# A change to a kernel

A Trainium2 kernel in raw Bass. Each change is traced through the code before it is run; then its result is given, and at the end why.

## The inputs

From the reference program:

~~~python
D_MODEL = 1024
BATCH = 1
SEQ = 256
DEPTH = 1
D_MIX = D_MODEL
SC_WIDTH = D_MIX // 4
SC_GROUPS = 4
SC_KERNEL = 3
GDN_WIDTH = D_MIX // 2
GDN_HEADS = 4
GDN_HEAD_DIM = GDN_WIDTH // GDN_HEADS
GDN_CONV = 4
GDN_CHUNK = 64
SB_WIDTH = D_MIX - SC_WIDTH - GDN_WIDTH
SB_HEADS = 4
SB_HEAD_DIM = SB_WIDTH // SB_HEADS
SB_BLOCK = 128
D_FF = 256 * ((8 * D_MODEL // 3 + 255) // 256)
FFN_CONV = 3
NORM_EPS = 1e-6
SPLIT_SIZES = (SC_WIDTH, SC_WIDTH, SC_WIDTH,
               GDN_WIDTH, GDN_WIDTH, GDN_WIDTH, GDN_WIDTH, GDN_HEADS, GDN_HEADS,
               SB_WIDTH, SB_WIDTH, SB_WIDTH)
D_IN_PROJ = 3 * SC_WIDTH + 4 * GDN_WIDTH + 2 * GDN_HEADS + 3 * SB_WIDTH
HEAD_DIM = 64
N_DIFF_HEADS = D_MODEL // 256
DIFF_WIDTH = N_DIFF_HEADS * 2 * HEAD_DIM
N_NAT_HEADS = D_MODEL // 128
NAT_WIDTH = N_NAT_HEADS * HEAD_DIM
MIX_WIDTH = DIFF_WIDTH + NAT_WIDTH
GRID_W = 64
NAT_KH_MAX = 8
NAT_KW = 16
Q_BLOCK = 128
N_EXPERTS = 32
TOP_K = 4
D_FF_EXPERT = D_MODEL
MOE_BLOCK = 128
def setup_inputs(seed=0):
    out = dict(first_inputs(seed))
    for name, value in second_inputs(seed + 1).items():
        if name != "x":
            out[name + "_2"] = value
    return out
def setup_inputs(seed=0):
    import zlib
    import numpy as np
    out = dict(_drawn_inputs(seed))
    spreads = {}
    factors = {'g_post_mix_2': 2.681,
     'lam_k2_2': 8.0,
     'g_subln_2': 2.942,
     'nat_rpb_2': 5.052,
     'g_post_ffn_2': 8.0,
     'b1_2': 8.0,
     'b2_2': 8.0}
    for name, (base, spread) in spreads.items():
        noise = np.random.default_rng([zlib.crc32(name.encode()), seed]).standard_normal(out[name].shape)
        drawn = base * np.exp(spread * noise) if base else spread * noise
        out[name] = __import__('jax').numpy.asarray(drawn.astype(out[name].dtype))
    for name, factor in factors.items():
        out[name] = (out[name] * factor).astype(out[name].dtype)
    return out
~~~

## The kernel

This version passes the check below. Parts that the changes do not touch are left out, as marked.

~~~python
from contextlib import ExitStack
import numpy as np
import concourse.bass as bass
from concourse import mybir
F32 = mybir.dt.float32
I32 = mybir.dt.int32
BF16 = mybir.dt.bfloat16
F32R = mybir.dt.float32r
ALU = mybir.AluOpType
ACT = mybir.ActivationFunctionType
AX_X = mybir.AxisListType.X
P = 128
# ... lines 13 to 15 left out
T = L // P
# ... lines 17 to 21 left out
NE = 32
# ... lines 23 to 26 left out
NPIECE = 4096
PIN, PADA, PMO, PUP, PDN, PIN2, POUT = 7, 12, 2, 11, 6, 6, 2
N_OF = {}
# ... lines 30 to 37 left out
NSLOT1, NLOW, NSLOT = 4, 8, 10
NPMAX = 64
CO, _at = {}, 0
for _n, _w in (("ident", P), ("ones", P), ("slot", P), ("before", P), ("count", NPMAX),
# ... lines 42 to 54 left out
def first_block_and_moe(nc, consts, vecs, stream, bada, rows, natb, w1, w2, b1, b2, x, out):
    ctx = ExitStack()
    with ctx:
# ... lines 58 to 64 left out
        def S(name):
            if name not in sems:
                sems[name] = ctx.enter_context(nc.semaphore(name))
            return sems[name]
        NORMS = [1, 2, "f", 3, "m", 4, "e"]
        SQUARES = dict(zip(NORMS, np.cumsum([T, T, T, T, 4, T, 4]).tolist()))
        STEPS = dict(
            pe_step=("ab ab_sum gcol gb kk krow xi_t vrow qsum at uw b0 a12 qq13 qq2 s2 o0 s3 o modc0 modc1 modc2 lams yd_turned lg pos posrow pmt cum pp"),
# ... lines 73 to 98 left out
        X = three(at(base, 2048), T)
        XN = three(at(base + 2048, 2048), T)
# ... lines 101 to 114 left out
        ident, ones, before, after = const("ident"), const("ones"), const("before"), const("after")
# ... lines 116 to 129 left out
        ssq, mean, rstd = small(4), small(2), small(2)
# ... lines 131 to 155 left out
        SB_AT = (2048, 0)
        MO_BANKS = (2, 3, 0, 1)
        ADA_BANK = (6, 7, 7)
        MODR = [at(base + 3584, 512), at(WORK + 5632, 512), at(EX + 4096, 512)]
        UC = W(6)
        UC2 = W(7)
        DQ, DK, NQ, NK, DV, NV = (W(i) for i in range(6))
        NB = at(EX, 4096)
        SC = [W(6, 512), at(WORK + 6 * 1024 + 512, 512)]
        PA = [W(7, 512), at(WORK + 7 * 1024 + 512, 512)]
        PT = [at(base + 2048, 512), at(base + 2560, 512)]
        DO = at(base + 3072, 1024)
        DSQ = at(BC, 256)
        YN = [at(BC + 512, 256), at(BC + 768, 256)]
        def r32(name, off, n):
            return nc.alloc_sbuf_tensor_at(name, [P, n], F32R, offset=mem_at + 4 * off)[:, :]
        HI = [r32(f"w_hi{i}", WORK + 8192 + NPIECE * i, NPIECE) for i in range(2)]
        LO = [r32(f"w_lo{s}", NPIECE * s, NPIECE) for s in range(NSLOT1)]
        XHI, XLO = three(r32("x_hi", base + 6144, 2048), KC), three(r32("x_lo", base + 4096, 2048), KC)
        GTHI, GTLO = r32("gt_hi", WORK, 22 * L), r32("gt_lo", EX, 22 * L)
        MO_YHI, MO_YLO = three(r32("mo_y_hi", WORK + 4096, 2048), KC), XLO
        OUT_YHI, OUT_YLO = XLO, XHI
        OUT_HI = (HI[0], LO[0])
        OUT_BANKS = (5, 6, 4, 0)
        WAB = three(r32("ab_w", EX + 256, 128), KC)
        SPLIT = [N_OF[part, j] for part, count in (("inp", PIN), ("up", PUP), ("dn", PDN), ("in2", PIN2)) for j in range(count)]
        def slot_of(n):
            s = n % NSLOT
            return ring[:, s, :] if s < NLOW else at((base + 4096, CST + NLASTING)[s - NLOW], NPIECE)
        B1P = at(EX + 4608, 1024).bitcast(BF16)
        B1 = at(EX, 2048)
        B1PARTS = 5
        tmp = [EX, EX + 4608]
        def temp(n):
            tmp[0] += n
            assert tmp[0] <= tmp[1]
            return at(tmp[0] - n, n)
        LG, MASK, EE, GATE, PM = (three(temp(64), T) for _ in range(5))
        LX, MR = three(temp(80), T), three(temp(80), T)
        V8, IR = three(temp(16), T), three(temp(16), T)
        GSUM, CNR, CCE, CCI = temp(2), temp(1), temp(1), temp(1)
        KEY, C32, RANK, POS = temp(1), temp(1), temp(2), temp(1)
        LAST = temp(NE)
        KEYS, ABOVE, PERM = temp(NE), three(temp(2 * NE), 2), temp(NE)
        OH, RM = temp(NPMAX), temp(NPMAX)
        PP, GP = three(temp(T * NPMAX), T), three(temp(T * NPMAX), T)
        B2 = at(tmp[0], 1024)
        GLU, LIN, SIG, HID, AT = (temp(256) for _ in range(5))
        YS, GS, XG = temp(256), temp(256), three(temp(256), 2)
        SEL, SG, SGT = three(temp(T * CAP), T), three(temp(256), T), temp(256)
        OHB = temp(CAP // 2).bitcast(BF16)
        PMT, GTT = temp(256), temp(256)
        passes = ctx.enter_context(nc.sbuf_tensor("passes", [1, 72 + 2 * NE], I32))
        H2R = XN
        slot_base = [len([n for n in range(NSTREAM) if n % NSLOT1 == s]) if s < NSLOT1 else 0 for s in range(NSLOT)]
        ESTEP = 5
# ... lines 212 to 217 stand in the diff
        I_UP = SPLIT.index(N_OF["up", 0])
        def wait_hi(eng, i, past_up=None):
            past_up = i > I_UP if past_up is None else past_up
            if not past_up and i in (0, I_UP):
                eng.wait_ge(S("hi_dve"), (0, I_UP).index(i) + 1)
            else:
                eng.wait_ge(S("hi_act"), i - 1 if past_up else i)
        IN_ORDER, X_ORDER = (0, 1, 2, 3), (0, 2, 1, 3)
        UPEEL = 3
        assert (PUP - UPEEL) % NSLOT1 == 0
        assert all(N_OF["up", j] + NSLOT1 == N_OF["up", j + NSLOT1] for j in range(UPEEL, PUP - NSLOT1))
        def piece(eng, n):
            eng.wait_ge(S(f"slot{n % NSLOT1}_loaded"), 16 * taken(n))
            return ring[:, n % NSLOT1, :]
        def used(n):
            part, j = PIECE_OF[n]
            if part in ("inp", "in2"):
                return S({"inp": "proj", "in2": "proj2"}[part]), 2 * j + 2
            if part in ("ada", "up"):
                return S(part), j + 1
            if (part, j) in (("mo", 1), ("dn", PDN - 1), ("out", 1)):
                return S({"mo": "mo_done", "dn": "down_done", "out": "out_done"}[part]), 4
            return S({"mo": "mo_k", "dn": "down_k", "out": "out_k"}[part]), (j + 1 if part == "dn" else 1)
        @block.sync
        def _(sp):
            sp.dma_start(at(base, 2048), x).then_inc(S("x_in"), 16)
            sp.dma_start(at(CST, NCONST), consts).then_inc(S("const_in"), 16)
            sp.dma_start(at(VEC, NVEC), vecs).then_inc(S("vec_in"), 16)
            def load(n):
                if n >= NSLOT1:
                    sp.wait_ge(*used(n - NSLOT1))
                sp.dma_start(ring[:, n % NSLOT1, :], stream[n]).then_inc(S(f"slot{n % NSLOT1}_loaded"), 16)
            for j in range(5):
                load(N_OF["inp", j])
            sp.wait_ge(S("xT"), 4)
            sp.dma_start(MODR[0], bada[:, 0:512]).then_inc(S("bada_in"), 16)
            for piece_ in (("inp", 5), ("inp", 6), ("ada", 0), ("mo", 0), ("ada", 1), ("mo", 1), ("ada", 2), ("ada", 3), ("ada", 4),
                           ("ada", 5), ("ada", 6), ("ada", 7)):
                load(N_OF[piece_])
            sp.wait_ge(S("sb_y"), 2)
            sp.dma_start(at(BC, 3072), rows).then_inc(S("rows_in"), 16)
            load(N_OF["up", 0])
            sp.dma_start(MODR[1], bada[:, 512:1024]).then_inc(S("bada_in"), 16)
            for j in range(1, PUP):
                load(N_OF["up", j])
            for piece_ in (("dn", 0), ("dn", 1), ("dn", 2), ("dn", 3), ("in2", 0), ("dn", 4), ("dn", 5), ("ada", 8), ("ada", 9), ("ada", 10)):
                load(N_OF[piece_])
            sp.dma_start(MODR[2], bada[:, 1024:1536]).then_inc(S("bada_in"), 16)
            for piece_ in (("ada", 11), ("in2", 1), ("in2", 2)):
                load(N_OF[piece_])
            sp.dma_start(NB, natb).then_inc(S("natb_in"), 16)
            for piece_ in (("out", 0), ("in2", 3), ("in2", 4), ("in2", 5), ("out", 1)):
                load(N_OF[piece_])
            def expert_piece(e, n):
                r = n % 6
                src = w1[bass.ds(4 * e + r, 1)] if r < 4 else w2[bass.ds(2 * e + r - 4, 1)]
                sp.dma_start(slot_of(n), src.rearrange("a p n -> (a p) n"))\
                  .then_inc(S(f"slot{n % NSLOT}_loaded"), 16)
            sp.wait_ge(*used(N_OF["in2", 5]))
            expert_piece(0, 2)
            expert_piece(1, 7)
            sp.wait_ge(S("sc_in"), 16)
            for part in range(3):
                sp.dma_start(B1[NE * part:NE * part + NE, :], b1).then_inc(S("b1_in"), 16)
            expert_piece(0, 4)
            sp.wait_ge(*used(N_OF["out", 0]))
            expert_piece(0, 1)
            expert_piece(1, 6)
            sp.wait_ge(S("nat_ov"), 4)
            expert_piece(0, 5)
# ... lines 288 to 294 stand in the diff
            expert_piece(NLOW // 6, NLOW)
            sp.wait_ge(*step("pp"))
            expert_piece((NLOW + 1) // 6, NLOW + 1)
            sp.wait_ge(*step("cum_in"))
            def expert_in_turn(i, n):
                return sp.value_load(passes[0:1, bass.ds(72 + ESTEP * i + n // 6, 1)], min_val=0, max_val=NE - 1)
            def last_pass(i, n):
                return sp.value_load(passes[0:1, bass.ds(72 + NE + ESTEP * i + n // 6, 1)], min_val=0, max_val=NPMAX - 1)
            def released(last, n):
                r = n % 6
                if r == 3:
                    sp.wait_ge(S("w1"), last + 1)
                elif r == 5:
                    sp.wait_ge(S("w2"), last + 1)
                else:
                    sp.wait_ge(S("wused"), 4 * last + min(r, 3) + 1)
            with sp.Fori(0, NTURN) as i:
                for j in range(EPIECES):
                    if j % 6 == 0:
                        last = last_pass(i, j)
                    if j == 0 or (NSLOT + j) % 6 == 0:
                        e = expert_in_turn(i, NSLOT + j)
                    released(last, j)
                    expert_piece(e, NSLOT + j)
            for n in range(NSLOT + NTURN * EPIECES, NE * 6):
                if n == NSLOT + NTURN * EPIECES or (n - NSLOT) % 6 == 0:
                    last = last_pass(0, n - NSLOT)
# ... lines 322 to 332 stand in the diff
            if i == 1:
                pe.wait_ge(S("const_in"), 16)
            for k in range(KC):
                for t in range(T):
                    o = 512 * (k // 2) + 256 * (k % 2) + 128 * t
                    last = nc.tensor.transpose(flat[:, o:o + 128], XN[:, t, 128 * k:128 * k + 128], ident)
                if k % 2:
                    last.then_inc(S("xT"), 1)
        def hT_ready(pe, i):
            pe.wait_ge(S("hT_dve"), 2 * (i - 2))
            pe.wait_ge(S("hT_act"), 2 * (i - 2))
        def out_hi(j, t, k0, k1):
            pe, wh = nc.tensor, OUT_HI[j]
            pe.wait_ge(S(f"out_w_hi{j}"), 1)
            for k in range(k0, k1):
                if j == 1:
                    pe.wait_ge(S("nat_lo"), k + 1)
                for y in (OUT_YHI, OUT_YLO):
                    for h in range(2):
                        o = 1024 * k + 512 * h
                        last = pe.matmul(bank(OUT_BANKS[2 * t + h]), y[:, 4 * j + k, 128 * t:128 * t + 128], wh[:, o:o + 512],
                                         start=(j == 0 and k == 0 and y is OUT_YHI), stop=False)
            return last
        def out_lo(j, t):
            pe, wl = nc.tensor, LO[N_OF["out", j] % NSLOT1]
            pe.wait_ge(S(f"out_w_lo{j}"), 1)
            for h in range(2):
                for k in range(4):
                    o = 1024 * k + 512 * h
                    last = pe.matmul(bank(OUT_BANKS[2 * t + h]), OUT_YHI[:, 4 * j + k, 128 * t:128 * t + 128], wl[:, o:o + 512],
                                     start=False, stop=(j == 1 and k == 3))
                if j == 1:
                    last.then_inc(S("out_done"), 1)
            return last
        def split_columns(i, slot, hi, regions, norm=None, past_up=None):
            first = [len(regions) == 2 or j % 2 == 0 for j in range(len(regions))]
            wh, wl = three(hi, KC), three(slot, KC)
            xh, xl = XHI, XLO
            def one(o, cols, t, w, x, **flags):
                if t is None:
                    return nc.tensor.matmul(o, w[:, k, cols], x[:, k, :], **flags)
                return nc.tensor.matmul(o, x[:, k, 128 * t:128 * t + 128], w[:, k, cols], **flags)
            wait_hi(nc.tensor, i, past_up)
            for j, (o, cols, t) in enumerate(regions):
                for k in range(KC):
                    if norm is not None and j == 0 and k % 2 == 0:
                        nc.tensor.wait_ge(S("x_split"), 4 * (norm - 1) + (X_ORDER if norm == 3 else IN_ORDER)[k // 2] + 1)
                    one(o, cols, t, wh, xh, start=(k == 0 and first[j]), stop=False, skip_group_check=True)
                    last = one(o, cols, t, wh, xl, start=False, stop=False, skip_group_check=True)
            last.then_inc(S("hi_used"), 1)
            nc.tensor.wait_ge(S("lo_ready"), i + 1)
            lasts = []
            for o, cols, t in regions:
                for k in range(KC):
# ... lines 387 to 389 left out
        def in_regions(j):
            made = []
            for g in (2 * j, 2 * j + 1):
                a0 = 256 * (g % 2)
                for c in range(2):
                    o = flat[:, 512 * (g % 4) + 256 * c:512 * (g % 4) + 256 * c + 256]
                    if g in (8, 9, 10):
                        made.append((o, slice(a0, a0 + 256), c))
                    else:
                        made.append((o, slice(a0 + 128 * c, a0 + 128 * c + 128), None))
# ... lines 400 to 405 left out
        def group_free(g):
            if g in (4, 5, 6, 7, 8, 9):
                nc.tensor.wait_ge(S("gconv_done"), g - 3)
            elif g >= 10:
# ... lines 410 to 431 left out
        def chunk(m, b):
            t, h = divmod(m, NH)
            return slice(L * h + P * t + GCH * b, L * h + P * t + GCH * b + GCH)
        def tile(b, m):
            return slice(GCH * b, GCH * b + GCH), slice(GCH * m, GCH * m + GCH)
        @block.tensor
        def _(pe):
# ... lines 439 to 468 left out
            last.then_inc(*signal("kk"))
# ... lines 470 to 564 left out
            lower, upper = slice(0, GCH), slice(GCH, P)
            def feat(m):
                return slice(P * m, P * m + P)
# ... lines 568 to 623 left out
            def sb_scores(hp):
                for i in range(2):
                    r, o = slice(64 * i, 64 * i + 64), SB_AT[hp] + 512 * i
# ... lines 627 to 655 left out
            def ada(j):
                g = j // 4
                wp = piece(pe, N_OF["ada", j]).rearrange("p (k c) -> p k c", k=2)
                for i in range(2):
                    k = 2 * (j % 4) + i
                    for q in range(4):
                        last = mm(bank(ADA_BANK[g])[32 * q:32 * q + 32], silc[:, k:k + 1].broadcast_to([P, 32]),
                                  wp[:, i, 512 * q:512 * q + 512], start=(k == 0), stop=(k == KC - 1))
# ... lines 664 to 723 left out
            def up(j, i, slot, hi, norm=None, past_up=None):
                o = 512 * (4 + 2 * (j % 2))
                regions = [(flat[:, o + 256 * c:o + 256 * c + 256], slice(128 * c, 128 * c + 128), None) for c in range(4)]
                split_columns(i, slot, hi, regions, norm, past_up)[-1].then_inc(S("up"), 1)
# ... lines 728 to 772 left out
            def in2_regions(j):
                made = []
                for g in (2 * j, 2 * j + 1):
                    b, a0 = 4 + g % 3, 256 * (g % 2)
                    if j in (2, 5):
                        made.append((g, bank(b), slice(0, 512), g % 2, True, True))
                    else:
                        made += [(g, flat[:, 512 * b + 256 * c:512 * b + 256 * c + 256], slice(a0 + 128 * c, a0 + 128 * c + 128),
# ... lines 781 to 816 left out
            def score_pair(u):
# ... lines 818 to 821 left out
                for t in range(T):
                    for i in range(2):
                        r = slice(64 * i, 64 * i + 64)
# ... lines 825 to 961 left out
                mm(flat[0:32, 2624:2625], MASK[:, t, :], ones[:, 0:1], start=(t == 0), stop=(t == T - 1))
            for t in range(T):
                last = mm(flat[0:32, 2625:2625 + NE], ones[:, 0:32], MASK[:, t, :], start=(t == 0), stop=(t == T - 1))
            last.then_inc(*signal("pos"))
            keep_busy(7, 2)
            pe.wait_ge(*step("cnr"))
            mm(flat[0:32, 3072:3104], POS[0:32].broadcast_to([32, 32]), ident[0:32, 0:32], start=True, stop=True)
            mm(flat[0:32, 3104:3136], CNR[0:32].broadcast_to([32, 32]), ident[0:32, 0:32], start=True, stop=True)\
              .then_inc(*signal("posrow"))
            pe.wait_ge(S("gate"), 2)
            for i, a in enumerate((PM, GATE)):
                for t in range(T):
                    o = 3584 + 256 * i + 128 * t
                    last = nc.tensor.transpose(flat[0:32, o:o + 128], a[:, t, :], ident)
            last.then_inc(*signal("pmt"))
            pe.wait_ge(*step("perm"))
            mm(flat[0:1, 3136:3168], CCE[0:32], PERM[0:32], start=True, stop=True)
            mm(flat[0:1, 3168:3200], CNR[0:32], PERM[0:32], start=True, stop=True)
            mm(flat[0:1, 3200:3232], const("rank")[0:32, NE + 1:NE + 2], PERM[0:32], start=True, stop=True)
            mm(flat[0:1, 3232:3233], CNR[0:32], ones[0:32, 0:1], start=True, stop=True).then_inc(*signal("cum"))
            keep_busy(4, 2)
            pe.wait_ge(S("pmt_in"), 1)
            pe.wait_ge(S("oh"), 2)
            for t in range(T):
                o = 2048 + NPMAX * t
                mm(flat[:, o:o + NPMAX], PMT[0:32, 128 * t:128 * t + 128], OH[0:32], start=True, stop=False)
                mm(flat[:, o:o + NPMAX], ones[0:32, :], RM[0:32], start=False, stop=True)
            for t in range(T):
                o = 2048 + 128 + NPMAX * t
                last = mm(flat[:, o:o + NPMAX], GTT[0:32, 128 * t:128 * t + 128], OH[0:32], start=True, stop=True)
            last.then_inc(*signal("pp"))
            pe.wait_ge(S("h2r_in"), 2)
            pe.wait_ge(S("b_in"), 16)
            pe.wait_ge(S("b1_parts"), B1PARTS)
            for t in range(T):
                for h in range(2):
                    mm(bank(2 * t + h), GTT[0:32, 128 * t:128 * t + 128], B2[0:32, 512 * h:512 * h + 512],
                       start=True, stop=False, skip_group_check=True)
            def gather():
                for t in range(T):
                    for q in range(4):
                        last = mm(flat[32 * q:32 * q + 32, 3072:3328], SEL[:, t, :], H2R[:, t, 256 * q:256 * q + 256],
                                  start=(t == 0), stop=(t == T - 1))
                last.then_inc(S("g"), 1)
            def gather_transpose():
                for b in range(2):
                    last = nc.tensor.transpose(flat[:, 3584 + 128 * b:3584 + 128 * b + 128], GS[:, 128 * b:128 * b + 128], ident)
                last.then_inc(S("h"), 1)
            def scatter(turn, signal):
                for q, t in ((0, turn), (2, turn), (1, 1 - turn), (3, 1 - turn)):
                    r = slice(32 * q, 32 * q + 32)
                    o = 1024 * t + 256 * q
                    last = mm(flat[:, o:o + 256], SGT[r, 128 * t:128 * t + 128], YS[r, :], start=False, stop=False,
                              skip_group_check=True)
# ... lines 1016 to 1023 stand in the diff
                                      start=(kk == 0 and b == 0), stop=(kk == 3 and b == 1))
                        if kk == 0 and b == 0:
                            for q in range(4):
                                mm(flat[32 * q:32 * q + 32, 2048:2560], OHB[0:3 * NE, :], B1P[0:3 * NE, 512 * q:512 * q + 512],
                                   start=False, stop=False)
                    if kk < 3:
                        last.then_inc(S("wused"), 1)
                last.then_inc(S("w1"), 1)
            def down1(loaded):
                for c in range(KC):
                    if c % 4 == 0:
                        wp = loaded(4 + c // 4)
                    for q in range(4):
                        last = mm(flat[32 * q:32 * q + 32, 3072:3328],
                                  AT[:, 128 * (c % 2) + 32 * (c // 2):128 * (c % 2) + 32 * (c // 2) + 32],
                                  wp[:, 1024 * (c % 4) + 256 * q:1024 * (c % 4) + 256 * q + 256],
                                  start=(c == 0), stop=(c == KC - 1))
                    if c == 3:
                        last.then_inc(S("wused"), 1)
                last.then_inc(S("w2"), 1)
            def one_pass(p, loaded):
                pe.wait_ge(S("xg"), p + 1)
                pe.wait_ge(S("ohb"), p + 1)
                pe.wait_ge(S("sgt_in"), p + 1)
                up1(loaded)
                pe.wait_ge(S("y_in"), p + 1)
                scatter(0, "scat_a")
                pe.wait_ge(S("sel"), p + 2)
                gather()
                pe.wait_ge(S("act"), p + 1)
                for b in range(2):
                    last = nc.tensor.transpose(flat[:, 2560 + 128 * b:2560 + 128 * b + 128], HID[:, 128 * b:128 * b + 128], ident)
                last.then_inc(S("at"), 1)
                pe.wait_ge(S("scat_a"), p + 1)
                scatter(1, "scat")
                pe.wait_ge(S("sg"), p + 1)
                for t in range(T):
                    last = nc.tensor.transpose(flat[:, 2048 + 128 * t:2048 + 128 * t + 128], SG[:, t, :], ident)
                last.then_inc(S("sgtp"), 1)
                pe.wait_ge(S("g_in"), p + 2)
                gather_transpose()
                pe.wait_ge(S("at_in"), p + 1)
                down1(loaded)
            pe.wait_ge(S("sel"), 1)
            pe.wait_ge(*step("cum_in"))
            gather()
            pe.wait_ge(S("g_in"), 1)
# ... lines 1071 to 1079 stand in the diff
                turns = pe.value_load(passes[0:1, j + NE:j + NE + 1], min_val=1, max_val=L // CAP)
                with pe.Fori(0, turns) as r:
                    one_pass(first + r, loaded)
            n_passes = pe.value_load(passes[0:1, 64:65], min_val=NE, max_val=NPMAX - 1)
            pe.wait_ge(S("y_in"), n_passes + 1)
            pe.wait_ge(S("sgt_in"), n_passes + 1)
            scatter(0, "scat_a")
            pe.wait_ge(S("scat_a"), n_passes + 1)
            scatter(1, "scat")
        def linked(eng, name):
            n = [0]
            def link(ins):
                n[0] += 1
                ins.then_inc(S(name), 1)
                eng.wait_ge(S(name), n[0])
            return link
        def table_of(func, to=1):
            nc.scalar.activation(warm[:, to:to + 1], warm[:, 0:1], func)
        def act_square(i):
            a = nc.scalar
            if i == 1:
# ... lines 1101 to 1107 stand in the diff
            act_square(i)
            a.wait_ge(S("rinv"), NORMS.index(i) + 1)
            a.activation(rstd, mean, ACT.Sqrt).then_inc(S("rstd"), 1)
            a.wait_ge(S("vec_in"), 16)
        def act_x_hi(i, scale):
            a = nc.scalar
            act_rstd(i)
            for b in range(4):
                a.wait_ge(S("xT"), 4 * (i - 1) + b + 1)
                for k in (2 * b, 2 * b + 1):
                    last = a.activation(XHI[:, k, :], flat[:, 256 * k:256 * k + 256], ACT.Copy, scale=scale[:, k:k + 1])
                last.then_inc(S("x_hi"), 1)
        def act_norm(i, scale, shift):
            a = nc.scalar
            act_rstd(i)
            for b in (1, 3):
                a.wait_ge(S("xT"), 4 * (i - 1) + b + 1)
                for k in (2 * b, 2 * b + 1):
                    last = a.activation(HT[:, k, :], flat[:, 256 * k:256 * k + 256], ACT.Identity,
                                        bias=shift[:, k:k + 1], scale=scale[:, k:k + 1])
                last.then_inc(S("hT_act"), 1)
        def w_hi(eng, i):
            n = SPLIT[i]
            slot = piece(eng, n)
            if i >= 2:
                eng.wait_ge(S("hi_used"), i - 1)
                eng.wait_ge(S("lo_ready"), i - 1)
            if eng is nc.vector:
                eng.tensor_copy(HI[i % 2], slot).then_inc(S("hi_dve"), 1)
            else:
                eng.activation(HI[i % 2], slot, ACT.Copy).then_inc(S("hi_act"), 1)
        def w_lo(i):
            v, s = nc.vector, SPLIT[i] % NSLOT1
            wait_hi(v, i)
            v.tensor_tensor(LO[s], ring[:, s, :], HI[i % 2].bitcast(F32), ALU.subtract).then_inc(S("lo_ready"), 1)
        def rows_hi(n, dst, signal):
            a = nc.scalar
            a.activation(dst, piece(a, n), ACT.Copy).then_inc(S(signal), 1)
        def rows_lo(n, hi, ready, turn, signal):
            v, s = nc.vector, n % NSLOT1
            v.wait_ge(S(ready), turn)
            v.tensor_tensor(LO[s], ring[:, s, :], hi.bitcast(F32), ALU.subtract).then_inc(S(signal), 1)
        def dve_rstd(link, i):
            v = nc.vector
            v.wait_ge(S("ssq"), SQUARES[i])
            link(v.tensor_scalar(mean, ssq[:, 0:2], 1.0 / D, EPS, ALU.mult, ALU.add))
            v.reciprocal(mean, mean).then_inc(S("rinv"), 1)
            v.wait_ge(S("rstd"), NORMS.index(i) + 1)
            for t in range(T):
                v.tensor_scalar(XN[:, t, :], X[:, t, :], rstd[:, t:t + 1], None, ALU.mult).then_inc(S("xn"), 1)
        def dve_x_lo(i, scale):
            v = nc.vector
            for b in range(4):
                v.wait_ge(S("x_hi"), 4 * (i - 1) + b + 1)
# ... lines 1162 to 1184 left out
        def _(a):
# ... lines 1186 to 1339 left out
            for t in range(T):
                a.wait_ge(S("xf"), t + 1)
                f(XN[:, t, :], X[:, t, :], ACT.Square, accum_out=ssq[:, t:t + 1]).then_inc(S("ssq"), 1)
            a.wait_ge(S("rinv"), NORMS.index("f") + 1)
            f(rstd, mean, ACT.Sqrt).then_inc(S("rstd"), 1)
# ... lines 1345 to 1357 left out
            def evac(v):
# ... lines 1359 to 1361 left out
                elif v >= 6:
# ... lines 1363 to 1449 left out
            for i in range(4):
                a.wait_ge(S("out_done"), i + 1)
                f((bank(1), bank(2), bank(3), XN[:, 1, 512:1024])[i], bank(OUT_BANKS[i]), ACT.Square, accum_out=ssq[:, i:i + 1]).then_inc(S("ssq"), 1)
            a.wait_ge(S("rinv"), NORMS.index("m") + 1)
            f(rstd, mean, ACT.Sqrt).then_inc(S("rstd"), 1)
# ... lines 1455 to 1481 left out
            f(rstd, mean, ACT.Sqrt).then_inc(S("rstd"), 1)
        @block.vector
        def _(v):
            link = linked(v, "dve_chain")
            tt, ts, stt = v.tensor_tensor, v.tensor_scalar, v.scalar_tensor_tensor
# ... lines 1487 to 1500 left out
            link(stt(v8, u8, -1.0, u8, ALU.mult, ALU.max))
# ... lines 1502 to 1508 left out
            stt(three(A8, T), three(u8, T), -1.0, ea4.unsqueeze(1).broadcast_to([P, T, 4]), ALU.mult, ALU.mult).then_inc(*signal("a8"))
# ... lines 1510 to 1516 left out
            def taps(j):
                dst = (KT, VT, QT)[j]
                for pp in range(2):
                    g = 2 * j + pp
                    v.wait_ge(S("gconv_first"), g + 1)
                    for tap in (2, 1, 0):
                        sh = 3 - tap
                        for c in range(2):
# ... lines 1525 to 1527 left out
                            last = stt(d, flat[:, o:o + 256 - sh], gconv[:, 4 * j + ch, tap:tap + 1], d, ALU.mult, ALU.add)
# ... lines 1529 to 1534 left out
            for b in range(2):
                r = slice(GCH * b, GCH * b + GCH)
# ... lines 1537 to 1539 left out
            v.wait_ge(*step("kk"))
# ... lines 1541 to 1587 left out
            for h in range(NH):
                last = stt(A1T[:, 128 * h:128 * h + 128], ident, eg[:, h, 127:128], flat[:, 3072 + 128 * h:3072 + 128 * h + 128], ALU.mult, ALU.add)
# ... lines 1590 to 1594 left out
            for h in range(NH):
                last = stt(A2T[:, 128 * h:128 * h + 128], ident, eg[:, NH + h, 63:64], flat[:, 3584 + 128 * h:3584 + 128 * h + 128], ALU.mult, ALU.add)
# ... lines 1597 to 1601 left out
            link(stt(OV, OV, 1.0 / P, QS, ALU.mult, ALU.add))
# ... lines 1603 to 1605 left out
            for t in range(T):
                for h in range(NH):
                    m = NH * t + h
                    last = stt(OG[:, 128 * m:128 * m + 128], flat[:, 1024 + 128 * m:1024 + 128 * m + 128], ORS[:, m:m + 1],
# ... lines 1610 to 1615 left out
            for t in range(T):
                v.wait_ge(S("y_gdn_hi"), t + 1)
                cols = slice(128 * t, 128 * t + 128)
                stt(MO_YLO[:, 0:4, cols], three(bank(2 + t), NH), vec("gnorm"), MO_YHI[:, 0:4, cols].bitcast(F32),
                    ALU.mult, ALU.subtract).then_inc(S("mo_gdn"), 1)
            v.wait_ge(*step("sc_prod"))
            for tap in (2, 1, 0):
                sh = 2 - tap
                for c in range(2):
# ... lines 1625 to 1627 left out
                    else:
                        last = stt(sy3[:, c, sh:L], sp3[:, c, 0:L - sh], w, sy3[:, c, sh:L], ALU.mult, ALU.add)
# ... lines 1630 to 1643 left out
            for hp in range(2):
                s1, s2 = three(SB1[hp], 2), three(SB2[hp], 2)
                v.wait_ge(S("sb_ln"), hp + 1)
                link(stt(s2, banks_of(hp), 0.0, s1, ALU.min, ALU.subtract))
                link(stt(s1, banks_of(hp), -1.0, s2, ALU.mult, ALU.add))
# ... lines 1649 to 1660 left out
            for hp in range(2):
                v.wait_ge(S("sb_y"), hp + 1)
                stt(MO_YLO[:, 6 + hp, :], flat[:, 2048 + 512 * hp:2048 + 512 * hp + 256], 1.0,
# ... lines 1664 to 1667 left out
            link(stt(GW1, MODC[:, 8:16], 1.0, vec("pre_mix"), ALU.add, ALU.mult))
            def residual(done, signal, banks):
                for t in range(T):
                    for h in range(2):
                        v.wait_ge(S(done), 2 * t + h + 1)
                        last = tt(X[:, t, 512 * h:512 * h + 512], X[:, t, 512 * h:512 * h + 512], bank(banks[2 * t + h]), ALU.add)
# ... lines 1674 to 1683 left out
            for j in range(PUP):
# ... lines 1685 to 1687 left out
                for tap in (1, 0):
                    sh = 2 - tap
                    for c in range(4):
                        last = stt(uc[:, 256 * c + sh:256 * c + 256], flat[:, o + 256 * c:o + 256 * c + 256 - sh],
# ... lines 1692 to 1710 left out
            v.wait_ge(S("rstd"), NORMS.index("f") + 1)
            for t in range(T):
                stt(X[:, t, :], X[:, t, :], rstd[:, t:t + 1], WFIN, ALU.mult, ALU.mult).then_inc(S("x3"), 1)
# ... lines 1714 to 1726 left out
            stt(GW2, MODC[:, 24:32], 1.0, vec("pre_ffn"), ALU.add, ALU.mult)
# ... lines 1728 to 1736 left out
            def softmax(u):
# ... lines 1738 to 1743 left out
                elif u >= 3:
                    v.wait_ge(S("pa"), (u - 1) // 2)
                if u < 8:
                    slope = 2.0 ** (-8.0 * (u // 2 + 1) / NH)
                    stt(s, const("dist"), -slope, z, ALU.mult, ALU.add).then_inc(S("sc_in"), 1)
# ... lines 1749 to 1753 left out
            def weigh(u):
# ... lines 1755 to 1762 left out
                if u < 8 and u % 2:
                    link(ts(r, r, nlam, None, ALU.mult))
                    for t in range(T):
                        last = stt(pa3[:, t, :], s3[:, t, :], r[:, t:t + 1], pa3[:, t, :], ALU.mult, ALU.add)
                    last.then_inc(S("pa"), 1)
                    v.wait_ge(S("pa"), w + 1)
                elif u < 8:
# ... lines 1770 to 1801 left out
            weigh(7)
            w_lo(i_in2 + 5)
            v.wait_ge(S("do"), 4)
            link(ts(DVAR, DVAR, 1.0 / P, EPS, ALU.mult, ALU.add))
            v.reciprocal(DVAR, DVAR).then_inc(*signal("d_var"))
            v.wait_ge(*step("d_root"))
            for j in range(8):
                last = ts(DO[:, 128 * j:128 * j + 128], DO[:, 128 * j:128 * j + 128], DRS[:, j:j + 1], None, ALU.mult)
            last.then_inc(*signal("d_scaled"))
            rows_lo(N_OF["out", 0], OUT_HI[0], "out_w_hi0", 1, "out_w_lo0")
            softmax(8)
            softmax(9)
            weigh(8)
            weigh(9)
            softmax(10)
            softmax(11)
            weigh(10)
            weigh(11)
            v.wait_ge(*step("yd_hi"))
            v.wait_ge(S("proj2"), 12)
            stt(OUT_YLO[:, 0:2, :], three(bank(7), 2), sub8, OUT_YHI[:, 0:2, :].bitcast(F32), ALU.mult, ALU.subtract)
            stt(OUT_YLO[:, 2:4, :], three(bank(4), 2), sub8, OUT_YHI[:, 2:4, :].bitcast(F32), ALU.mult, ALU.subtract)\
              .then_inc(*signal("yd_lo"))
            softmax(12)
            softmax(13)
            weigh(12)
            weigh(13)
            rows_lo(N_OF["out", 1], OUT_HI[1], "out_w_hi1", 1, "out_w_lo1")
            softmax(14)
            softmax(15)
            nat_lo(0)
            weigh(14)
            weigh(15)
            nat_lo(1)
            v.wait_ge(S("b1_in"), 48)
            b1_part(0, 3 * NE)
            b1_rest(1, 2 * NE)
            b1_part(1, 2 * NE)
            nat_lo(2)
            nat_lo(3)
            b1_rest(2, NE)
            b1_part(2, NE)
            def gated(which, banks, gate, signal):
                def by_gate(i):
                    hs = slice(512 * (i % 2), 512 * (i % 2) + 512)
                    tt(XN[:, i // 2, hs], bank(banks[i]), gate[:, hs], ALU.mult).then_inc(S("by_gate"), 1)
                for i in range(3):
                    v.wait_ge(S("ssq"), SQUARES[which] - 3 + i)
                    by_gate(i)
                v.wait_ge(S("ssq"), SQUARES[which])
                s4 = ssq.rearrange("p (t h) -> p t h", t=T)
                link(tt(mean.unsqueeze(2), s4[:, :, 0:1], s4[:, :, 1:2], ALU.add))
                link(ts(mean, mean, 1.0 / D, EPS, ALU.mult, ALU.add))
                v.reciprocal(mean, mean).then_inc(S("rinv"), 1)
# ... lines 1856 to 1865 stand in the diff
            link(v.memset(LX[:, :, 32:36], -3.0e38))
            v.wait_ge(*step("lg"))
            link(tt(LG, three(flat[:, 2048:2112], T), vec("brt").unsqueeze(1).broadcast_to([P, T, NE]), ALU.add))
            link(v.tensor_copy(LX[:, :, 0:32], LG))
            for t in range(T):
                link(v.max(V8[:, t, :], LG[:, t, :]))
            link(v.tensor_copy(IR[:, :, 0:4], V8[:, :, 0:4]))
            for t in range(T):
                link(v.match_replace(MR[:, t, 0:36], IR[:, t, :], LX[:, t, 0:36], 3.0e38))
            tt(MASK, MR[:, :, 0:32], LG, ALU.not_equal).then_inc(*signal("mask"))
            tt(EE, LG, V8[:, :, 0:1].broadcast_to([P, T, NE]), ALU.subtract).then_inc(*signal("lgs"))
            v.wait_ge(*step("mask"))
            v.wait_ge(*step("ee"))
            link(tt(EE, EE, MASK, ALU.mult))
            link(v.tensor_reduce(GSUM, EE, AX_X, ALU.add))
            link(v.reciprocal(GSUM, GSUM))
            tt(GATE, EE, GSUM.unsqueeze(2).broadcast_to([P, T, NE]), ALU.mult).then_inc(S("gate"), 1)
            v.wait_ge(*step("pos"))
            link(stt(PM, MASK, -1000.0, three(flat[:, 2560:2624], T), ALU.mult, ALU.add))
            ts(PM, PM, 1000.0, None, ALU.add).then_inc(S("gate"), 1)
            cnt, count, rank = flat[0:32, 2624:2625], const("count")[0:32, :], const("rank")[0:32, :]
            ts(KEY[0:32], cnt, float(NE), rank[:, NE:NE + 1], ALU.mult, ALU.add)
            link(ts(C32[0:32], cnt, 1.0 / CAP, None, ALU.mult))
            link(stt(KEYS[0:32], flat[0:32, 2625:2625 + NE], float(NE), rank[:, 0:NE], ALU.mult, ALU.add))
            ts(ABOVE[0:32, 1, :], count[:, 0:NE], C32[0:32], None, ALU.is_lt)
            link(ts(ABOVE[0:32, 0, :], KEYS[0:32], KEY[0:32], None, ALU.is_gt))
            link(v.tensor_reduce(RANK[0:32], ABOVE[0:32], AX_X, ALU.add))
            ts(CNR[0:32], RANK[0:32, 1:2], 1.0, None, ALU.max)
            stt(KEYS[0:32], rank[:, NE + 8:], RANK[0:32, 0:1], count[:, 0:NE], ALU.is_equal, ALU.mult,
                accum_out=POS[0:32]).then_inc(*signal("cnr"))
            v.wait_ge(*step("cnr"))
            ts(PERM[0:32], count[:, 0:NE], POS[0:32], None, ALU.is_equal)
            v.wait_ge(*step("posrow"))
            link(ts(KEYS[0:32], flat[0:32, 3072:3104], POS[0:32], None, ALU.is_lt))
            link(tt(KEYS[0:32], KEYS[0:32], flat[0:32, 3104:3136], ALU.mult))
            v.tensor_reduce(CCE[0:32], KEYS[0:32], AX_X, ALU.add).then_inc(*signal("perm"))
            v.wait_ge(*step("perm"))
            link(tt(CCI[0:32], CCE[0:32], CNR[0:32], ALU.add))
            link(ts(OH[0:32], count, CCI[0:32], None, ALU.is_lt))
            stt(OH[0:32], count, CCE[0:32], OH[0:32], ALU.is_ge, ALU.mult).then_inc(S("oh"), 1)
            link(ts(RM[0:32], count, CCE[0:32], -float(CAP), ALU.subtract, ALU.mult))
            v.wait_ge(S("oh"), 1)
            tt(RM[0:32], RM[0:32], OH[0:32], ALU.mult).then_inc(S("oh"), 1)
            for part in (1, 2):
                link(v.tensor_copy(OH[NE * part:NE * part + NE, :], OH[0:NE, :]))
            v.wait_ge(*step("pmt"))
            link(v.tensor_copy(PMT[0:32], flat[0:32, 3584:3840]))
            v.tensor_copy(GTT[0:32], flat[0:32, 3840:4096]).then_inc(S("pmt_in"), 1)
            v.wait_ge(*step("cum"))
            v.tensor_copy(passes[0:1, 0:32], flat[0:1, 3136:3168])
            v.tensor_copy(passes[0:1, 32:64], flat[0:1, 3168:3200])
            link(v.tensor_copy(LAST[0:1], flat[0:1, 3136:3168]))
            stt(passes[0:1, 72 + NE:72 + 2 * NE], LAST[0:1], -1.0, flat[0:1, 3168:3200], ALU.add, ALU.add)
            v.tensor_copy(passes[0:1, 72:72 + NE], flat[0:1, 3200:3232])
            v.tensor_copy(passes[0:1, 64:65], flat[0:1, 3232:3233]).then_inc(*signal("cum_in"))
# ... lines 1921 to 1927 left out
            slot = const("slot")
            def select(p):
                for t in range(T):
                    last = ts(SEL[:, t, :], slot[:, 0:CAP], PP[:, t, bass.ds(p, 1)], None, ALU.is_equal)
                last.then_inc(S("sel"), 1)
            def select_gated(p):
                v.tensor_copy(OHB[0:3 * NE, :], OH[0:3 * NE, bass.ds(p, 1)].broadcast_to([3 * NE, CAP])).then_inc(S("ohb"), 1)
                for t in range(T):
                    last = ts(SG[:, t, :], slot, PP[:, t, bass.ds(p, 1)], GP[:, t, bass.ds(p, 1)], ALU.is_equal, ALU.mult)
                last.then_inc(S("sg"), 1)
            def swiglu(p):
                v.wait_ge(S("w1"), p + 1)
# ... lines 1940 to 1943 left out
                stt(HID, LIN, 1.0, GLU, ALU.add, ALU.mult).then_inc(S("hid"), 1)
# ... lines 1945 to 1962 left out
            gated("e", (0, 1, 2, 3), G2B, "x5")
def _constants():
# ... lines 1965 to 1974 left out
    put("slot", j % CAP)
# ... lines 1976 to 1997 left out
def _layout(inputs):
# ... lines 1999 to 2046 left out
    w1 = g["w1_2"][0].reshape(NE, 4, 2, P, 4, 256, 2).transpose(0, 1, 3, 2, 4, 6, 5).reshape(NE * 4, P, NPIECE)
    w2 = g["w2_2"][0].reshape(NE, 2, 4, P, 1024).transpose(0, 1, 3, 2, 4).reshape(NE * 2, P, NPIECE)
    b1 = g["b1_2"][0].reshape(NE, 4, 256, 2).transpose(0, 1, 3, 2).reshape(NE, 2048)
    return {
        "consts": _constants(), "vecs": vec, "stream": stream, "bada": bada.reshape(P, 1536),
        "rows": np.broadcast_to(rows, (P, 3072)), "natb": nb.transpose(2, 0, 1, 3).reshape(P, 4096),
        "w1": w1, "w2": w2, "b1": b1, "b2": g["b2_2"][0],
# ... lines 2054 to 2067 left out
~~~

## The check

Each version is built for the chip and then run in the instruction-level simulator with its race detector on. The run must end, and the outputs must be finite and agree with the reference within bounds. A version can fail by a data race, a semaphore race, a deadlock, NaN or inf, wrong values, a read of memory that it has not written, or a refusal by the build. The simulator fills memory that was never written with NaN and refuses most reads of bytes that still belong to an earlier tile.

## Change 1, to the kernel above

~~~diff
--- before.py
+++ after.py
@@ -212,6 +212,7 @@
         EPIECES = 6 * ESTEP
         NTURN = NE // ESTEP
         assert EPIECES % NSLOT == 0
+        LAST_W1 = 6 * (NE - 1) + 3
         block = ctx.enter_context(nc.Block())
         def taken(n, slots=NSLOT1):
             return n // slots + 1
@@ -288,7 +289,7 @@
             sp.wait_ge(*used(N_OF["out", 1]))
             expert_piece(0, 0)
             expert_piece(0, 3)
-            sp.wait_ge(S("x4"), T)
+            sp.wait_ge(S("x4"), 2 * T)
             sp.wait_ge(S("b1_parts"), B1PARTS)
             sp.dma_start(B2[0:NE, :], b2).then_inc(S("b_in"), 16)
             sp.wait_ge(S("h2r"), T)
@@ -322,11 +323,16 @@
                 if n == NSLOT + NTURN * EPIECES or n % 6 == 0:
                     e = expert_in_turn(0, n)
                 released(last, n - NSLOT)
-                expert_piece(e, n)
-            for t in range(T):
-                sp.wait_ge(S("x5"), t + 1)
-                sp.dma_start(out[:, 1024 * t:1024 * t + 1024], X[:, t, :]).then_inc(S("stored"), 16)
-            sp.wait_ge(S("stored"), 32)
+                if n == LAST_W1:
+                    src = w1[bass.ds(4 * e + 3, 1)].rearrange("a p n -> (a p) n")
+                    sp.dma_start(slot_of(n)[:, 0:2048], src[:, 0:2048]).then_inc(S("last_half"), 16)
+                    sp.dma_start(slot_of(n)[:, 2048:4096], src[:, 2048:4096]).then_inc(S(f"slot{n % NSLOT}_loaded"), 16)
+                else:
+                    expert_piece(e, n)
+            for i in range(2 * T):
+                sp.wait_ge(S("x5"), i + 1)
+                sp.dma_start(out[:, 512 * i:512 * i + 512], X[:, i // 2, 512 * (i % 2):512 * (i % 2) + 512]).then_inc(S("stored"), 16)
+            sp.wait_ge(S("stored"), 16 * 2 * T)
         def pe_norm(i):
             pe = nc.tensor
             pe.wait_ge(S("xn"), T * i)
@@ -1016,8 +1022,8 @@
                 last.then_inc(S(signal), 1)
             def up1(loaded):
                 for kk in range(4):
-                    wp = loaded(kk)
                     for b in range(2):
+                        wp = loaded(kk, b)
                         for q in range(4):
                             last = mm(flat[32 * q:32 * q + 32, 2048:2560], XG[:, b, 32 * kk:32 * kk + 32],
                                       wp[:, 2048 * b + 512 * q:2048 * b + 512 * q + 512],
@@ -1071,9 +1077,15 @@
             pe.wait_ge(S("pmt_in"), 1)
             gather_transpose()
             for j in range(NE):
-                def loaded(r):
+                def loaded(r, b=1):
                     n = 6 * j + r
                     s = n % NSLOT
+                    if b == 0:
+                        if n == LAST_W1:
+                            pe.wait_ge(S("last_half"), 16)
+                            return slot_of(n)
+                    elif r < 4 and n != LAST_W1:
+                        return slot_of(n)
                     pe.wait_ge(S(f"slot{s}_loaded"), 16 * (slot_base[s] + n // NSLOT + 1))
                     return slot_of(n)
                 first = pe.value_load(passes[0:1, j:j + 1], min_val=0, max_val=NPMAX - 1)
@@ -1101,7 +1113,7 @@
                 a.wait_ge(S("x_in"), 16)
             for t in range(T):
                 if i != 1:
-                    a.wait_ge(S(f"x{i}"), t + 1)
+                    a.wait_ge(S(f"x{i}"), 2 * (t + 1) if i == 4 else t + 1)
                 a.activation(XN[:, t, :], X[:, t, :], ACT.Square, accum_out=ssq[:, t:t + 1]).then_inc(S("ssq"), 1)
         def act_rstd(i):
             a = nc.scalar
@@ -1856,10 +1868,11 @@
                 by_gate(3)
                 v.wait_ge(S("rstd"), NORMS.index(which) + 1)
                 v.wait_ge(S("by_gate"), 4 if which == "m" else 8)
-                for t in range(T):
-                    stt(X[:, t, :], XN[:, t, :], rstd[:, t:t + 1], X[:, t, :], ALU.mult, ALU.add).then_inc(S(signal), 1)
+                for i in range(2 * T):
+                    t, hs = i // 2, slice(512 * (i % 2), 512 * (i % 2) + 512)
+                    stt(X[:, t, hs], XN[:, t, hs], rstd[:, t:t + 1], X[:, t, hs], ALU.mult, ALU.add).then_inc(S(signal), 1)
             gated("m", OUT_BANKS, G1B, "x4")
-            v.wait_ge(S("x4"), T)
+            v.wait_ge(S("x4"), 2 * T)
             dve_rstd(link, 4)
             dve_hT(4, GW2, MODC[:, 16:24])
             v.memset(IR[:, :, 4:8], -3.0e38)
~~~

### Trace

1. The hunks in order.
 a. Adds the constant `LAST_W1 = 6 * (NE - 1) + 3`.
 b. SP waits `x4` at `2 * T` before loading B2 (was `T`).
 c. In the SP tail loop, piece `LAST_W1` becomes two half DMAs, on a new semaphore `last_half` and on the slot's semaphore. The output store becomes four 512-column DMAs on `x5` and `stored`.
 d. `up1` calls `loaded(kk, b)` inside the `b` loop.
 e. The PE's `loaded(r, b=1)` waits on `last_half`, on the slot semaphore, or on nothing.
 f. `act_square` waits `2 * (t + 1)` of `x4` for i = 4.
 g. `gated` writes X in four half rows, four increments of its signal, and DVE waits `x4` at `2 * T`.

2. Constants. `NE = 32`, `ESTEP = 5`, so `EPIECES = 30` and `NTURN = 32 // 5 = 6`. `NSLOT = 10`, and 30 % 10 = 0, so the assert holds. `LAST_W1 = 6 * 31 + 3 = 189`: the fourth w1 piece of the last position in the order. T = 2 follows from the old code, which stored two 1024-column halves for t in `range(T)` and waited `stored` at 32.

3. Hunk g, the residual. For i = 0..3, t = 0, 0, 1, 1 and hs = 0:512, 512:1024 alternating. `stt(X[:, t, hs], XN[:, t, hs], rstd[:, t:t + 1], X[:, t, hs], ...)` covers the same elements as the two whole rows did. The scalar is a [128, 1] column as before. Each of the four calls increments, so `x4` ends at 4 and `x5` at 4. Is XN complete when read? The wait on `by_gate` at 4, or 8 for "e", precedes all four calls. This closes.

4. Hunk f. `act_square(4)` with t = 0 waits `x4` at 2, with t = 1 at 4. It writes `XN[:, t, :]` and reads `X[:, t, :]`. Could ACT overwrite XN[:, 0] while the second half's stt still reads it? Count 2 comes only after i = 0 and i = 1 have completed, both halves of row 0, since the DVE queue is strict FIFO and the increments ride on the instructions. The other users of `act_square` keep `t + 1`. The DVE's own `v.wait_ge(S("x4"), 2 * T)` asks for 4 before `dve_rstd` rewrites `mean`. This is sound on the printed lines; any reader of `x4` in the omitted lines cannot be traced.

5. Hunk b. SP asks for 4 of `x4` before `sp.dma_start(B2[0:NE, :], b2)`. Four increments arrive, so it can pass, with the same meaning as the earlier 2 of 2.

6. Hunk c, output. For i = 0: wait `x5` at 1, columns 0:512 from X[:, 0, 0:512]. For i = 1: 512:1024 from X[:, 0, 512:1024]. For i = 3: 1536:2048 from X[:, 1, 512:1024], wait 4. `gated("e", ..., "x5")` gives four increments in that order. The final wait is 16 * 4 = 64, and four DMAs add 64. The stores are disjoint. This closes.

7. Hunk d with e, ordinary pieces. Position j = 0, r = 0, b = 0: n = 0, not 189, so the code falls to the slot wait, `16 * (slot_base[0] + 0 + 1)`. With b = 1 it takes `elif r < 4 and n != LAST_W1` and returns without a wait. Is the second half covered? The b = 0 wait on the same engine asked for the full 16 of the whole-piece DMA. The Trainium skill's DMA page says that the full 16 means all of the data landed. `down1` calls `loaded(4 + c // 4)` with b = 1; r is 4 or 5, the `elif` is false, and the slot wait remains. This closes.

8. Which SP code loads piece 189? The question matters because only `if n == LAST_W1:` in the tail issues the `last_half` DMA. The Fori runs i = 0..5 and j = 0..29, calling `expert_piece(e, NSLOT + j)`. Trip 0 loads pieces 10 to 39, trip 3 loads 100 to 129, and trip 5 loads 160 to 189. Piece 189 is therefore the last piece of the Fori, at i = 5, j = 29. Inside the Fori it is loaded whole by the unchanged `expert_piece`, on `slot9_loaded`.

9. The tail runs `for n in range(NSLOT + NTURN * EPIECES, NE * 6)`: 10 + 180 = 190 to 192, so n = 190 and 191. Neither equals 189. These are r = 4 and r = 5 of position 31, the w2 halves. The test `n == LAST_W1` is a Python test, false both times, so neither half DMA is ever emitted.

10. Does anything else increment `last_half`? The diff has only that one `.then_inc(S("last_half"), 16)`, and the name is new in this change. The semaphore stays at 0.

11. Does the PE reach the wait? `for j in range(NE)` is unrolled; at j = 31, `up1` calls `loaded(3, 0)`, n = 189, b = 0, and `pe.wait_ge(S("last_half"), 16)` is emitted. It sits inside `pe.Fori(0, turns)`, and `turns` is loaded with `min_val=1`, from `ts(CNR[0:32], RANK[0:32, 1:2], 1.0, None, ALU.max)`, so at least one pass runs for every expert. The wait is executed on every input.

12. Consequence. PE stops before the kk = 3 matmuls of position 31. `w1` for that pass never increments, so DVE's `swiglu` waits at `v.wait_ge(S("w1"), p + 1)`; `gated("e")` is never reached, and SP sits at `x5` >= 1. SP may also hold piece 190 or 191 on earlier releases, but nothing there feeds `last_half`.

13. Forecast. The re-counted `x4`, `x5` and `stored` all balance, and the skipped b = 1 waits are covered by the b = 0 waits. The fault is certain on every schedule: the split piece is 189, but the tail begins at 190, so the PE waits for ever on a semaphore with no producer. Nothing printed suggests a race or a refusal ahead of it. A hang is expected.

Verdict before the run: it deadlocks (chance of passing: 3 in 100).

### Result

The version deadlocked.

~~~text
DeadlockException: Deadlock detected!
simulate(): machine quiescent with 44 timeline(s) still parked — deadlock:
  core 0 I-10170: parked on SemWait { wait: SyncWait { sync_type: semaphore, id: 138, ant_name: Some("w1"), wait_mode: sem_ge_reg, wait_value: None, wait_reg: Some("DVE_tmp_10152") }, receive_overhead_ns: 7 }
  core 0 I-10239: parked on SemWait { wait: SyncWait { sync_type: semaphore, id: 96, ant_name: Some("barrier_Pool_Activation_PE_DVE_SP_gather"), wait_mode: sem_ge_imm, wait_value: Some(4), wait_reg: None }, receive_overhead_ns: 8 }
  core 0 I-701: parked on SemWait { wait: SyncWait { sync_type: semaphore, id: 140, ant_name: Some("x5"), wait_mode: sem_ge_imm, wait_value: Some(1), wait_reg: None }, receive_overhead_ns: 0 }
  core 0 I-8421: parked on SemWait { wait: SyncWait { sync_type: semaphore, id: 210, ant_name: Some("last_half"), wait_mode: sem_ge_imm, wait_value: Some(16), wait_reg: None }, receive_overhead_ns: 29 }
[cut]
~~~

## Trying a fix

Steps 8 to 11 found it: the parked I-8421 waits `last_half` at 16, but 189 is piece 29 of trip 5, so the tail starts at 190. The waits on `w1` and `x5` at 1 follow. `NTURN` at 5 moves pieces 160 to 189 into the tail.

~~~diff
--- before.py
+++ after.py
@@ -211,5 +211,5 @@
         ESTEP = 5
         EPIECES = 6 * ESTEP
-        NTURN = NE // ESTEP
+        NTURN = NE // ESTEP - 1
         assert EPIECES % NSLOT == 0
         LAST_W1 = 6 * (NE - 1) + 3
~~~

The tail now runs 160 to 191 and emits both halves of 189. Its first `last` is position 25 and its first `e` position 26; both refresh every six pieces, and slots and releases stay as before. `slot9_loaded` still reaches 16 * 19 = 304. Risks are more register loads on SP, slicing the dynamic source, and a left-out reader of `x4` or `NTURN`. None looks likely. Chance of passing: 86 in 100.

The patched version passed the check.

The pass confirms that both half loads of piece 189 are now issued and the re-counted `x4`, `x5` and `stored` balance; no hunk was tested alone, and the version was not run on a chip. The patch cures the fault. It gives up one trip of the hardware loop: thirty more pieces are unrolled on SP. Splitting the load at `j` = 29 inside the Fori would by the code also serve, but it splits pieces 39, 69 and so on to 189: `last_half` would then rise by 16 per trip, and the PE's wait on it for piece 189 would have to be at 96. That was not run.

## Why change 1 failed

The rule comes from the code: every wait that is executed needs emitted increments that bring its semaphore to the awaited count. Before the change, the wait for piece 189 had them: `expert_piece` in the hardware loop raised its slot's semaphore, and the PE waited on that same semaphore, so it did not matter which part of the stream issued the piece. A chip would hang too; the Trainium skill's page on debugging hangs names unsatisfiable semaphore waits as a usual cause. Chip: not run.

The trace in hindsight. Steps 8 to 11 decided it, and recounted they hold.

Step 12 left open that "SP may also hold piece 190 or 191 on earlier releases"; the message shows a wait for the first `x5`, which SP reaches only past both. Step 4 left open the omitted readers of `x4`; the patched version keeps those counts and passes. Step 2 drew T = 2 from the old store loop, since the definition of L is left out.

To carry over. When one item of a stream split between a hardware loop and an unrolled tail gets its own load and semaphore, compute which part issues that item. A Python test in the tail emits nothing for an item the hardware loop loads, while the consumer's wait on the new semaphore is still emitted.
